# A change to a kernel

A Trainium2 kernel in Tile for eight cores. Each change is traced through the code before it is run; then its result is given, and at the end why.

## The inputs

From the reference program:

~~~python
D_MODEL = 1024
BATCH = 1
SEQ = 1024
DEPTH = 1
N_MIXERS = 2
N_META = 16
FOX_HEADS = 16
FOX_HEAD_DIM = D_MODEL // FOX_HEADS
FOX_Q_BLOCK = 128
HGRN_EXPAND = 128
HGRN_HEADS = D_MODEL // HGRN_EXPAND
HGRN_DK = HGRN_EXPAND
HGRN_DV = D_MODEL // HGRN_HEADS
HGRN_CHUNK = 64
FFN_HIDDEN = -(-8 * D_MODEL // (3 * 256)) * 256
N_FOX = (DEPTH + N_MIXERS - 1) // N_MIXERS
N_HGRN = DEPTH // N_MIXERS
EPS = 1e-6
kernel_name = "fox_hgrn2_interleaved_meta_trunk"
_drawn_inputs = setup_float32
def setup_float32(seed: int = 0) -> dict:
    key = jax.random.key(0)
    ks = jax.random.split(key, 18)
    D = D_MODEL
    nrm = lambda k, shape, fan: jax.random.normal(k, shape, jnp.float32) * fan ** -0.5
    gain = lambda k, shape: 1.0 + 0.02 * jax.random.normal(k, shape, jnp.float32)
    return {
        "x": jax.random.normal(ks[0], (BATCH, SEQ, D), jnp.float32),
        "meta_tokens": jax.random.normal(ks[1], (N_META, D), jnp.float32),
        "attn_norm": gain(ks[2], (DEPTH, D)),
        "ffn_norm": gain(ks[3], (DEPTH, D)),
        "final_norm": gain(ks[4], (D,)),
        "fox_w_in": nrm(ks[5], (N_FOX, D, 4 * D + FOX_HEADS), D),
        "fox_b_f": jax.random.uniform(ks[6], (N_FOX, FOX_HEADS), jnp.float32, 1.0, 4.0),
        "fox_q_norm": gain(ks[7], (N_FOX, FOX_HEAD_DIM)),
        "fox_k_norm": gain(ks[8], (N_FOX, FOX_HEAD_DIM)),
        "fox_w_out": nrm(ks[9], (N_FOX, D, D), D),
        "hgrn_w_in": nrm(ks[10], (N_HGRN, D, 4 * D), D),
        "hgrn_lower_bounds": 0.1 * jax.random.normal(ks[11], (DEPTH, D), jnp.float32),
        "hgrn_g_norm": gain(ks[12], (N_HGRN, HGRN_DV)),
        "hgrn_w_out": nrm(ks[13], (N_HGRN, D, D), D),
        "ffn_w_in": nrm(ks[14], (DEPTH, D, 2 * FFN_HIDDEN), D),
        "ffn_w_out": nrm(ks[15], (DEPTH, FFN_HIDDEN, D), FFN_HIDDEN),
    }
def setup_float32(seed=0):
    import zlib
    import numpy as np
    out = dict(_drawn_inputs(seed))
    spreads = {}
    factors = {'meta_tokens': 3.561,
     'attn_norm': 8.0,
     'ffn_norm': 4.117,
     'final_norm': 2.873,
     'fox_q_norm': 8.0,
     'fox_k_norm': 8.0}
    for name, (base, spread) in spreads.items():
        noise = np.random.default_rng([zlib.crc32(name.encode()), seed]).standard_normal(out[name].shape)
        drawn = base * np.exp(spread * noise) if base else spread * noise
        out[name] = __import__('jax').numpy.asarray(drawn.astype(out[name].dtype))
    for name, factor in factors.items():
        out[name] = (out[name] * factor).astype(out[name].dtype)
    return out
def setup_inputs():
    return {k: jnp.asarray(v).astype(jnp.bfloat16) for k, v in setup_float32(0).items()}
~~~

## The kernel

This version passes the check below.

~~~python
import concourse.bass as bass
import concourse.tile as tile
from concourse import mybir
BF, F16, F32 = mybir.dt.bfloat16, mybir.dt.float16, mybir.dt.float32
ACT = mybir.ActivationFunctionType
ALU = mybir.AluOpType
AX = mybir.AxisListType
D = 1024
KT = 8
NT = 8
HID = 2816
HB = 22
EPS = 1e-6
NA = 69
CS = 16.0
def input_shard_spec():
    return {}
def kernel(tc, ins, outs):
    nc = tc.nc
    pid = nc.sync.partition_id()
    x = ins["x"][0]
    meta = ins["meta_tokens"]
    w_in = ins["fox_w_in"][0]
    out = outs[0][0]
    cpool = tc.sbuf_pool(name="const", bufs=1)
    work = tc.sbuf_pool(name="work", bufs=2)
    pp = tc.psum_pool(name="psum", bufs=1)
    with cpool as cp, work as wk, pp as ps:
        def bank(dt=F32, tag="bk", bufs=6):
            return ps.tile([128, 512 if dt == F32 else 1024], dt, name=tag, tag=tag, bufs=bufs)
        xg = [cp.tile([128, 4, D], BF, name="w8", tag="w8", bufs=16) for _ in range(2)]
        xt = [xg[i // 4][:, i % 4, :] for i in range(NT)]
        def load_x(eng, i, n):
            eng.dma_start(out=xg[i // 4][:, i % 4:i % 4 + n, :],
                          in_=x[i * 128:(i + n) * 128, :].rearrange("(j p) d -> p j d", p=128))
        load_x(nc.scalar, 0, 2)
        g12 = cp.tile([8, 128], BF, name="g12")
        nc.scalar.dma_start(out=g12[:], in_=ins["attn_norm"][0].rearrange("(kt p) -> kt p", p=128))
        xm = cp.tile([16, D], BF, name="xm")
        nc.scalar.dma_start(out=xm[:], in_=meta[:, :])
        gqk = cp.tile([64, 2], BF, name="gqk")
        nc.gpsimd.dma_start(out=gqk[:, 0:1], in_=ins["fox_q_norm"][0].rearrange("(p o) -> p o", o=1))
        nc.gpsimd.dma_start(out=gqk[:, 1:2], in_=ins["fox_k_norm"][0].rearrange("(p o) -> p o", o=1))
        nc.scalar.preload_act_table_set("natural_log_exp_and_others")
        wraw = cp.tile([128, KT, 514], BF, name="wraw", tag="wraw_act")
        w_src = w_in[:, 0:4 * D].rearrange("(kt p) (s c) -> p kt s c", p=128, s=4)
        for s in range(4):
            nc.sync.dma_start(out=wraw[:, :, s * 128:(s + 1) * 128],
                              in_=w_src[:, :, s, bass.ds(pid * 128, 128)])
        load_x(nc.sync, 2, 2)
        nc.sync.dma_start(
            out=wraw[:, :, 512:514],
            in_=w_in[:, bass.ds(pid * 2 + 4 * D, 2)].rearrange("(kt p) n -> p kt n", p=128))
        bfb = cp.tile([128, 2], BF, name="bfb")
        nc.sync.dma_start(out=bfb[:], in_=ins["fox_b_f"][0:1, bass.ds(pid * 2, 2)].broadcast_to([128, 2]))
        load_x(nc.sync, 4, 2)
        load_x(nc.sync, 6, 2)
        wfi_src = ins["ffn_w_in"][0].rearrange("(kt p) n -> p kt n", p=128)
        wfo_src = ins["ffn_w_out"][0].rearrange("(b p) n -> p b n", p=128)
        wo_src = ins["fox_w_out"][0].rearrange("(kt p) n -> p kt n", p=128)
        wfi, wfo, wo = {}, [], []
        def load_wfi(b):
            if b < 20:
                for a, o in enumerate((0, HID)):
                    t = cp.tile([128, KT, 512], BF, name="w8", tag="w8", bufs=16)
                    nc.sync.dma_start(out=t[:], in_=wfi_src[:, :, o + b * 128:o + b * 128 + 512])
                    for j in range(4):
                        wfi[a, b + j] = (t, j * 128)
                return
            t = cp.tile([128, KT, 512], BF, name="w8", tag="w8", bufs=16)
            for a, o in enumerate((0, HID)):
                nc.sync.dma_start(out=t[:, :, a * 256:(a + 1) * 256], in_=wfi_src[:, :, o + 20 * 128:o + 22 * 128])
                for j in range(2):
                    wfi[a, 20 + j] = (t, a * 256 + j * 128)
        def load_rows(src, lst, b, e):
            t = cp.tile([128, 4, D], BF, name="w8", tag="w8", bufs=16)
            nc.sync.dma_start(out=t[:, 0:e - b, :], in_=src[:, b:e, :])
            lst.extend((t, j) for j in range(e - b))
        hT = [cp.tile([128, 4, D], BF, name="w8", tag="w8", bufs=16) for _ in range(2)]
        for t in hT:
            nc.vector.memset(t[:, 0, 0:1], 0.0)
        hTm = cp.tile([128, KT, 16], BF, name="hTm")
        load_wfi(0)
        load_rows(wo_src, wo, 0, 4)
        load_rows(wo_src, wo, 4, 8)
        xown = cp.tile([128, D], BF, name="xown")
        nc.sync.dma_start(out=xown[:], in_=x[bass.ds(pid * 128, 128), :])
        gffn = cp.tile([128, D], BF, name="gffn")
        nc.sync.dma_start(out=gffn[:], in_=ins["ffn_norm"][0:1, :].broadcast_to([128, D]))
        for b in range(4, HB, 4):
            load_wfi(b)
        gfin = cp.tile([128, D], BF, name="gfin")
        nc.sync.dma_start(out=gfin[:], in_=ins["final_norm"].rearrange("(o n) -> o n", o=1).broadcast_to([128, D]))
        for b in range(0, HB, 4):
            load_rows(wfo_src, wfo, b, min(HB, b + 4))
        ones_f = cp.tile([128, 128], F32, name="ones_f")
        nc.gpsimd.memset(ones_f[:], 1.0)
        ident = cp.tile([128, 128], F16, name="ident")
        identb = cp.tile([128, 128], BF, name="identb")
        for t in (ident, identb):
            nc.gpsimd.affine_select(out=t[:], in_=ones_f[:], pattern=[[-1, 128]], compare_op=ALU.is_equal,
                                    fill=0.0, base=0, channel_multiplier=1)
        neg_f = cp.tile([128, 128], F32, name="neg_f")
        nc.gpsimd.memset(neg_f[:], -1.0 / CS)
        upper = cp.tile([128, 128], F32, name="upper")
        nc.gpsimd.affine_select(out=upper[:], in_=neg_f[:], pattern=[[1, 128]], compare_op=ALU.is_ge,
                                fill=0.0, base=0, channel_multiplier=-1)
        zero_f = cp.tile([128, 128], F32, name="zero_f")
        nc.gpsimd.memset(zero_f[:], 0.0)
        mqk = cp.tile([128, 128], BF, name="mqk")
        nc.gpsimd.affine_select(out=mqk[:], in_=zero_f[:], pattern=[[-1, 128]], compare_op=ALU.is_ge,
                                fill=-1e30, base=0, channel_multiplier=1)
        mkq = cp.tile([128, 128], BF, name="mkq")
        nc.gpsimd.affine_select(out=mkq[:], in_=zero_f[:], pattern=[[1, 128]], compare_op=ALU.is_ge,
                                fill=-1e30, base=0, channel_multiplier=-1)
        expo = cp.tile([128, 4], F32, name="expo")
        nc.gpsimd.memset(expo[:], -0.5)
        def rstd(out_ap, ss_ap, n, cols):
            p = ss_ap.shape[0]
            tmp = wk.tile([128, 4], F32, name="rs_tmp", tag="rs_tmp", bufs=4)
            nc.gpsimd.tensor_scalar(out=tmp[0:p, 0:cols], in0=ss_ap, scalar1=1.0 / n, scalar2=EPS, op0=ALU.mult, op1=ALU.add)
            nc.gpsimd.tensor_tensor(out=out_ap, in0=tmp[0:p, 0:cols], in1=expo[0:p, 0:cols], op=ALU.pow)
        g1 = cp.tile([128, KT], F32, name="g1")
        fbuf = cp.tile([128, 2, 9], F32, name="fbuf")
        nc.vector.memset(fbuf[:, :, 0], 1e4)
        logf = cp.tile([128, 2, 9], F32, name="logf")
        pre = cp.tile([128, 2, 10], F32, name="pre")
        nc.vector.memset(pre[:, :, 0], 0.0)
        cneg = cp.tile([128, 2, 9], F32, name="cneg")
        vaug = cp.tile([128, 9, 130], BF, name="vaug")
        nc.vector.memset(vaug[:, :, 64:65], 1.0)
        qk = cp.tile([128, 9, 4, 72], F16, name="qk")
        nc.gpsimd.memset(qk[:, :, 0:2, 64:66], 0.0)
        nc.gpsimd.memset(qk[:, :, 0:2, 66:69], CS)
        nc.gpsimd.memset(qk[:, :, 2:4, 64:66], CS)
        kgain = cp.tile([128, 1], F32, name="kgain")
        nc.gpsimd.memset(kgain[:], 1.0)
        wg = cp.tile([128, KT, 514], F16, name="wg", tag="wg_hy")
        def gains(dst):
            pt = bank(BF)
            nc.tensor.transpose(pt[:, 0:8], g12[:], identb[0:8, 0:8])
            nc.vector.tensor_copy(dst[:], pt[:, 0:8])
        def scale_w(c0, c1):
            for kt in range(KT):
                nc.vector.tensor_scalar(out=wg[:, kt, c0:c1], in0=wraw[:, kt, c0:c1], scalar1=g1[:, kt:kt + 1], scalar2=None, op0=ALU.mult)
        qT = [cp.tile([128, 1024], F16, name=f"qT{h}", tag=f"qT{h}") for h in range(2)]
        kT = [cp.tile([128, 1024], F16, name=f"kT{h}", tag=f"kT{h}") for h in range(2)]
        kTm = cp.tile([128, 2, 16], F16, name="kTm")
        for t in (kTm, kT[0], qT[0], kT[1], qT[1]):
            nc.gpsimd.memset(t[64:128], 0.0)
        sig = cp.tile([128, 8, 128], F32, name="sig")
        obuf = cp.tile([128, 8, 128], BF, name="obuf")
        oT = cp.tile([128, 1024], BF, name="oT")
        st_ = {}
        def busy(n):
            b = bank()
            for _ in range(n):
                nc.tensor.matmul(b[:, 0:256], lhsT=identb[:], rhs=hT[0][:, 0, 0:256], start=True, stop=True)
        def tile_of(i):
            return (xm, 16) if i == 0 else (xt[i - 1], 128)
        def xT(i, kt, n=1):
            if i == 0:
                return hTm[:, kt:kt + n, :]
            return hT[kt // 4][:, kt % 4:kt % 4 + n, (i - 1) * 128:i * 128]
        def a_stat(i):
            xx, p = tile_of(i)
            junk = wk.tile([128, D], BF, name="junk", tag="junk", bufs=1)
            ss = wk.tile([128, 1], F32, name="ss", tag="ss", bufs=4)
            nc.scalar.activation(out=junk[0:p, :], in_=xx[0:p, :], func=ACT.Square, accum_out=ss[0:p, :])
            r = wk.tile([128, 3], F32, name="r", tag="r", bufs=6)
            rstd(r[0:p, 0:1], ss[0:p, :], D, 1)
            nc.gpsimd.tensor_scalar(out=r[0:p, 1:2], in0=ss[0:p, :], scalar1=EPS / D, scalar2=EPS * EPS, op0=ALU.mult, op1=ALU.add)
            nc.gpsimd.tensor_scalar(out=r[0:p, 2:3], in0=r[0:p, 0:1], scalar1=-1.0, scalar2=None, op0=ALU.mult)
            st_["r", i] = r
        def a_transpose(i):
            xx, p = tile_of(i)
            bv = bank(BF, "po", 2)[:].rearrange("p (k t) -> p k t", t=128)
            for kt in range(KT):
                nc.tensor.transpose(bv[:, kt, 0:p], xx[0:p, kt * 128:(kt + 1) * 128], identb[0:p, 0:p])
            nc.vector.tensor_copy(xT(i, 0, 4), bv[:, 0:4, 0:p])
            nc.scalar.copy(xT(i, 4, 4), bv[:, 4:8, 0:p])
        def a_projqk(i):
            p = tile_of(i)[1]
            r = st_["r", i]
            pj = bank()
            for kt in range(KT):
                nc.tensor.matmul(pj[0:p, 0:256], lhsT=xT(i, kt), rhs=wg[:, kt, 0:256], start=(kt == 0), stop=(kt == KT - 1))
            pj4 = pj[0:p, 0:256].rearrange("p (a d) -> p a d", d=64)
            sq = wk.tile([128, 4, 64], F32, name="sq", tag="sq", bufs=2)
            nc.scalar.activation(out=sq[0:p], in_=pj4, func=ACT.Square)
            s4 = wk.tile([128, 4], F32, name="s4", tag="s4", bufs=3)
            nc.vector.reduce_sum(s4[0:p, :], sq[0:p], axis=AX.X)
            r4 = wk.tile([128, 4], F32, name="r4", tag="r4", bufs=3)
            tmp = wk.tile([128, 4], F32, name="rs_tmp", tag="rs_tmp", bufs=4)
            nc.gpsimd.tensor_scalar(out=tmp[0:p, :], in0=s4[0:p, :], scalar1=1.0 / 64, scalar2=r[0:p, 1:2], op0=ALU.mult, op1=ALU.add)
            nc.gpsimd.tensor_tensor(out=r4[0:p, :], in0=tmp[0:p, :], in1=expo[0:p, :], op=ALU.pow)
            st_["p", i] = (pj4, r4)
        def a_projv(i):
            p = tile_of(i)[1]
            r = st_["r", i]
            pj = bank()
            for kt in range(KT):
                nc.tensor.matmul(pj[0:p, 0:258], lhsT=xT(i, kt), rhs=wg[:, kt, 256:514], start=(kt == 0), stop=(kt == KT - 1))
            nc.vector.tensor_scalar(out=vaug[0:p, i, :].rearrange("p (h d) -> p h d", d=65)[:, :, 0:64],
                                    in0=pj[0:p, 0:128].rearrange("p (h d) -> p h d", d=64), scalar1=r[0:p, 0:1], scalar2=None, op0=ALU.mult)
            nc.vector.scalar_tensor_tensor(out=fbuf[0:p, :, i], in0=pj[0:p, 256:258], scalar=r[0:p, 0:1], in1=bfb[0:p, :], op0=ALU.mult, op1=ALU.add)
            if i:
                nc.scalar.activation(out=sig[:, i - 1, :], in_=pj[0:p, 128:256], func=ACT.Exp, scale=r[0:p, 2:3])
        def a_norm(i):
            p = tile_of(i)[1]
            pj4, r4 = st_["p", i]
            nc.vector.tensor_tensor(out=qk[0:p, i, :, 0:64], in0=pj4, in1=r4[0:p, :].unsqueeze(2).broadcast_to([p, 4, 64]), op=ALU.mult)
        def a_logf(lo, i):
            n = i + 1 - lo
            z = fbuf[:, :, lo:i + 1]
            la = wk.tile([128, 2, 5], F32, name="la", tag="la", bufs=2)
            nc.scalar.activation(out=la[:, :, 0:n], in_=z, func=ACT.Abs)
            nc.scalar.activation(out=la[:, :, 0:n], in_=la[:, :, 0:n], func=ACT.Exp, scale=-1.0)
            nc.scalar.activation(out=la[:, :, 0:n], in_=la[:, :, 0:n], func=ACT.Ln, bias=1.0)
            nc.vector.scalar_tensor_tensor(out=logf[:, :, lo:i + 1], in0=z, scalar=0.0, in1=la[:, :, 0:n], op0=ALU.min, op1=ALU.subtract)
            for h in range(2):
                nc.vector.tensor_tensor_scan(out=pre[:, h, lo + 1:i + 2], data0=ones_f[:, 0:n], data1=logf[:, h, lo:i + 1],
                                             initial=pre[:, h, lo:lo + 1], op0=ALU.mult, op1=ALU.add)
        def a_cumsum(lo, i):
            pc = bank()
            pcv = pc[:, 0:18].rearrange("p (h a) -> p h a", h=2)[:, :, lo:i + 1]
            nc.tensor.matmul(pcv, lhsT=upper[:], rhs=logf[:, :, lo:i + 1], start=True, stop=False)
            nc.tensor.matmul(pcv, lhsT=neg_f[:], rhs=pre[:, :, lo:i + 1], start=False, stop=True)
            kc = [qk[:, lo:i + 1, 2:4, 66 + lv].rearrange("p a h -> p h a") for lv in range(3)]
            cn = cneg[:, :, lo:i + 1]
            nc.vector.tensor_copy(kc[0], pcv)
            nc.vector.tensor_tensor(out=kc[1], in0=pcv, in1=kc[0], op=ALU.subtract)
            nc.vector.tensor_tensor(out=cn, in0=pcv, in1=kc[0], op=ALU.subtract)
            nc.vector.tensor_tensor(out=kc[2], in0=cn, in1=kc[1], op=ALU.subtract)
        def a_kTm():
            nc.vector.scalar_tensor_tensor(out=kgain[0:64, :], in0=gqk[:, 0:1], scalar=0.125, in1=gqk[:, 1:2], op0=ALU.mult, op1=ALU.mult)
            pt = bank(F16)
            for h in range(2):
                nc.tensor.transpose(pt[0:NA, h * 16:(h + 1) * 16], qk[0:16, 0, 2 + h, 0:NA], ident[0:16, 0:16])
            nc.vector.tensor_scalar(out=kTm[0:NA].rearrange("p h t -> p (h t)"), in0=pt[0:NA, 0:32], scalar1=kgain[0:NA, :], scalar2=None, op0=ALU.mult)
        def a_qT(g, h):
            pt = bank(F16)
            for j in range(4):
                nc.tensor.transpose(pt[0:NA, j * 128:(j + 1) * 128], qk[:, 1 + 4 * g + j, h, 0:NA], ident[:])
            nc.scalar.copy(qT[h][0:NA, g * 512:g * 512 + 512], pt[0:NA, 0:512])
        def a_kT(g, h):
            pt = bank(F16)
            for j in range(4):
                nc.tensor.transpose(pt[0:NA, j * 128:(j + 1) * 128], qk[:, 1 + 4 * g + j, 2 + h, 0:NA], ident[:])
            nc.vector.tensor_scalar(out=kT[h][0:NA, g * 512:g * 512 + 512], in0=pt[0:NA, 0:512], scalar1=kgain[0:NA, :], scalar2=None, op0=ALU.mult)
        def gate(g):
            s = sig[:, 4 * g:4 * g + 4, :]
            nc.scalar.activation(out=s, in_=s, func=ACT.Ln, bias=1.0)
            nc.scalar.activation(out=s, in_=s, func=ACT.Exp, scale=-1.0)
        def p1(h, t0, nt):
            mx = wk.tile([128, 4, 3], F32, name="mx", tag="mx", bufs=2)
            pm = bank()
            for j in range(nt):
                i = t0 + j
                nc.tensor.matmul(pm[:, j * 16:(j + 1) * 16], lhsT=qT[h][:, i * 128:(i + 1) * 128], rhs=kTm[:, h, :], start=True, stop=True)
            nc.vector.reduce_max(mx[:, 0:nt, 0], pm[:, 0:nt * 16].rearrange("p (j k) -> p j k", k=16), axis=AX.X)
            yield
            for j in range(nt):
                i = t0 + j
                n = (i + 1) * 128
                lq = qT[h][:, i * 128:(i + 1) * 128]
                for a in range(0, n, 512):
                    e = min(n, a + 512)
                    b = bank()
                    nc.tensor.matmul(b[:, 0:e - a], lhsT=lq, rhs=kT[h][:, a:e], start=True, stop=e != n)
                    if e == n:
                        nc.tensor.matmul(b[:, e - a - 128:e - a], lhsT=identb[:], rhs=mqk[:], start=False, stop=True)
                    nc.vector.reduce_max(mx[:, j, 1 + a // 512:2 + a // 512], b[:, 0:e - a], axis=AX.X)
                    yield
            m = wk.tile([128, 4], F32, name="m", tag="m", bufs=2)
            nc.vector.reduce_max(m[:, 0:nt], mx[:, 0:nt, 0:2 + t0 // 4], axis=AX.X)
            nm = wk.tile([128, 4, 2], F16, name="nm", tag="nm", bufs=2)
            nc.vector.tensor_scalar(out=nm[:, 0:nt, 0], in0=m[:, 0:nt], scalar1=-1.0 / CS, scalar2=None, op0=ALU.mult)
            nc.vector.scalar_tensor_tensor(out=nm[:, 0:nt, 1], in0=m[:, 0:nt], scalar=-1.0 / CS, in1=nm[:, 0:nt, 0], op0=ALU.mult, op1=ALU.subtract)
            yield
            pt = bank(F16)
            for j in range(nt):
                nc.tensor.transpose(pt[64:66, j * 128:(j + 1) * 128], nm[:, j, :], ident[:])
            nc.vector.tensor_copy(qT[h][64:66, t0 * 128:(t0 + nt) * 128], pt[64:66, 0:nt * 128])
            yield
        def p2(h, t0, nt):
            v0, W = 64 * h, nt * 128
            po = bank(F32, "po", 2)
            pov = po[:].rearrange("p (i n) -> p i n", n=128)
            qc = qT[h][:, t0 * 128:t0 * 128 + W]
            n_left = [nt + t0 * nt + nt * (nt + 1) // 2]
            def pv(parts):
                for (j, w, q0, off) in parts:
                    kp = w.shape[0]
                    for i4 in range(q0 // 128, nt):
                        n_left[0] -= 1
                        nc.tensor.matmul(pov[:, i4, 0:65], lhsT=w[:, off + i4 * 128 - q0:off + i4 * 128 - q0 + 128],
                                         rhs=vaug[0:kp, j, v0:v0 + 65], start=(j == 0 and i4 == 0), stop=(n_left[0] == 0))
            b = bank()
            nc.tensor.matmul(b[0:16, 0:W], lhsT=kTm[:, h, :], rhs=qc, start=True, stop=True)
            pTm = wk.tile([16, 512], BF, name="pTm", tag="pTm", bufs=2)
            nc.scalar.activation(out=pTm[:, 0:W], in_=b[0:16, 0:W], func=ACT.Exp)
            todo = [[(0, pTm, 0, 0)]]
            yield
            per = 512 // W
            groups = [tuple(range(j, j + per)) for j in range(0, t0, per)]
            groups += [(t0,), (t0 + 1, t0 + 3), (t0 + 2,)] if nt == 4 else [(t0, t0 + 1)]
            for grp in groups:
                b = bank()
                off, parts = 0, []
                pT = wk.tile([128, 512], BF, name="pT", tag="pT", bufs=6)
                for j in grp:
                    q0 = max(0, 128 * (j - t0))
                    n = W - q0
                    diag_ = j >= t0
                    nc.tensor.matmul(b[:, off:off + n], lhsT=kT[h][:, j * 128:(j + 1) * 128], rhs=qc[:, q0:W], start=True, stop=not diag_)
                    if diag_:
                        nc.tensor.matmul(b[:, off:off + 128], lhsT=identb[:], rhs=mkq[:], start=False, stop=True)
                    parts.append((j + 1, pT, q0, off))
                    off += n
                nc.scalar.activation(out=pT[:, 0:off], in_=b[:, 0:off], func=ACT.Exp)
                todo.append(parts)
                if len(todo) > 2:
                    pv(todo.pop(0))
                yield
            for t in todo:
                pv(t)
                yield
            assert n_left[0] == 0
            dcol, d0 = (64, 0) if h == 0 else (0, 1)
            rd = wk.tile([128, 4], F32, name="rd", tag="rd", bufs=2)
            nc.vector.reciprocal(rd[:, 0:nt], pov[:, 0:nt, dcol])
            for i4 in range(nt):
                i = t0 + i4
                nc.vector.scalar_tensor_tensor(out=obuf[:, i, 64 * h:64 * h + 64], in0=pov[:, i4, d0:d0 + 64], scalar=rd[:, i4:i4 + 1],
                                               in1=sig[:, i, 64 * h:64 * h + 64], op0=ALU.mult, op1=ALU.mult)
            yield
        def o_transpose(c):
            pt = bank(BF)
            for i4 in range(4):
                nc.tensor.transpose(pt[:, i4 * 128:(i4 + 1) * 128], obuf[:, 4 * c + i4, :], identb[:])
            nc.vector.tensor_copy(oT[:, c * 512:(c + 1) * 512], pt[:, 0:512])
        def piece(g):
            return lambda: next(g)
        def emit(*steps):
            for st in steps:
                if isinstance(st, tuple):
                    g, n = st
                    if n:
                        for _ in range(n):
                            next(g)
                    else:
                        for _ in g:
                            pass
                else:
                    st()
        def mix(g, f, ng=0):
            k = 0
            while ng == 0 or k < ng:
                if next(f, StopIteration) is StopIteration:
                    return
                if next(g, StopIteration) is StopIteration:
                    return
                k += 1
        with tc.manual_schedule(engines={mybir.EngineType.PE, mybir.EngineType.DVE, mybir.EngineType.Activation, mybir.EngineType.Pool}):
            gains(g1)
            a_transpose(1)
            a_stat(1)
            a_transpose(2)
            a_stat(2)
            a_transpose(0)
            a_stat(0)
            scale_w(0, 256)
            a_projqk(0)
            a_projqk(1)
            scale_w(256, 514)
            a_transpose(3)
            a_stat(3)
            for i in range(9):
                if 1 <= i and i + 3 < 9:
                    a_transpose(i + 3)
                if i >= 2:
                    a_projqk(i)
                if i == 6:
                    a_cumsum(0, 4)
                a_projv(i)
                if i >= 1:
                    a_norm(i - 1)
                if i == 4:
                    a_logf(0, 4)
                if 1 <= i and i + 3 < 9:
                    a_stat(i + 3)
                if i == 7:
                    a_kTm()
                    a_kT(0, 0)
                    a_qT(0, 0)
            a0, b0, c0, d0, d2 = p1(0, 0, 4), p1(1, 0, 4), p1(0, 4, 4), p1(1, 4, 2), p1(1, 6, 2)
            A0, B0, C0, D0, D2 = p2(0, 0, 4), p2(1, 0, 4), p2(0, 4, 4), p2(1, 4, 2), p2(1, 6, 2)
            emit((a0, 2), lambda: a_logf(5, 8), (a0, 1), lambda: a_kT(0, 1), lambda: a_qT(0, 1), lambda: a_norm(8), (a0, 3),
                 lambda: a_cumsum(5, 8), (b0, 2), (a0, 0), (b0, 1), lambda: a_qT(1, 0), (b0, 1), lambda: gate(0),
                 (A0, 2), (b0, 2), (A0, 1), lambda: a_kT(1, 0), (b0, 0), (A0, 1), lambda: a_kT(1, 1), lambda: a_qT(1, 1))
            emit((c0, 2), (A0, 0))
            mix(B0, c0, 6)
            emit(lambda: gate(1), (c0, 1), (d0, 2), (c0, 0))
            emit((B0, 0))
            mix(C0, d0, 3)
            emit((d2, 1), (d0, 0), lambda: o_transpose(0))
            mix(C0, d2, 4)
            emit((D0, 2), (d2, 0), (D0, 2), (C0, 0), (D0, 0))
            emit((D2, 0))
            o_transpose(1)
        orow = cp.tile([128, 8, 128], BF, name="orow")
        with tc.collective(replica_groups=[list(range(8))], shared_outs=[orow[:]], sems=1) as cc:
            (recv,) = cc.sems
            inc = cc.remote_dma_broadcast_einops(orow[:], oT[:].rearrange("p (s t) -> p s t", s=8), remote_sem=recv, rearrange="R p S t -> S p R t")
            cc.wait_inc(recv, inc, acquire=[orow[:]])
        hy = cp.tile([128, 2, 2, 512], F32, name="hy", tag="wg_hy")
        h1, y = hy[:, 0], hy[:, 1]
        hg = cp.tile([128, 2, 512], BF, name="hg", tag="qT0")
        hfT = cp.tile([128, KT, 128], F16, name="hfT", tag="qT1")
        ss2 = cp.tile([128, 2, 2], F32, name="ss2")
        rr = cp.tile([128, 4], F32, name="rr")
        def square(src, k, a):
            jk = wk.tile([128, 512], BF, name="jk2", tag="jk2", bufs=1)
            nc.scalar.activation(out=jk[:], in_=src[:, a, :], func=ACT.Square, accum_out=ss2[:, k, a:a + 1])
        def row_rstd(k):
            nc.gpsimd.tensor_tensor(out=rr[:, 2:3], in0=ss2[:, k, 0:1], in1=ss2[:, k, 1:2], op=ALU.add)
            rstd(rr[:, k:k + 1], rr[:, 2:3], D, 1)
        with tc.manual_schedule(engines={mybir.EngineType.PE, mybir.EngineType.DVE, mybir.EngineType.Activation}):
            busy(16)
            for a in range(2):
                b = bank()
                for kt in range(KT):
                    nc.tensor.matmul(b[:], lhsT=orow[:, kt, :], rhs=wo[kt][0][:, wo[kt][1], a * 512:(a + 1) * 512], start=(kt == 0), stop=(kt == KT - 1))
                nc.vector.tensor_tensor(out=h1[:, a, :], in0=b[:], in1=xown[:, a * 512:(a + 1) * 512], op=ALU.add)
                square(h1, 0, a)
                nc.vector.tensor_tensor(out=hg[:, a, :], in0=h1[:, a, :], in1=gffn[:, a * 512:(a + 1) * 512], op=ALU.mult)
            busy(20)
            row_rstd(0)
            diag = wk.tile([128, 128], F16, name="diag", tag="diag", bufs=1)
            nc.vector.tensor_scalar(out=diag[:], in0=ident[:], scalar1=rr[:, 0:1], scalar2=None, op0=ALU.mult)
            for a in range(2):
                b = bank()
                for j in range(4):
                    nc.tensor.matmul(b[:, j * 128:(j + 1) * 128], lhsT=hg[:, a, j * 128:(j + 1) * 128], rhs=diag[:], start=True, stop=True)
                bv = b[:].rearrange("p (k t) -> p k t", t=128)
                if a:
                    nc.scalar.copy(hfT[:, 4:8, :], bv)
                else:
                    nc.vector.tensor_copy(hfT[:, 0:4, :], bv)
            busy(4)
        act = cp.tile([128, HB, 128], BF, name="act", tag="wraw_act")
        for b0 in range(0, HB, 4):
            n = min(4, HB - b0)
            b = (bank(), bank())
            for j in range(n):
                for a, o in enumerate((0, HID)):
                    wt, w0 = wfi[a, b0 + j]
                    for kt in range(KT):
                        nc.tensor.matmul(b[a][:, j * 128:(j + 1) * 128], lhsT=wt[:, kt, w0:w0 + 128], rhs=hfT[:, kt, :], start=(kt == 0), stop=(kt == KT - 1))
            sg = wk.tile([128, 512], F32, name="sg", tag="sg", bufs=2)
            nc.scalar.activation(out=sg[:, 0:n * 128], in_=b[0][:, 0:n * 128], func=ACT.Silu)
            nc.vector.tensor_tensor(out=act[:, b0:b0 + n, :], in0=b[1][:, 0:n * 128].rearrange("p (j t) -> p j t", t=128),
                                    in1=sg[:, 0:n * 128].rearrange("p (j t) -> p j t", t=128), op=ALU.mult)
        for a in range(2):
            b = bank()
            for k_ in range(HB):
                nc.tensor.matmul(b[:], lhsT=act[:, k_, :], rhs=wfo[k_][0][:, wfo[k_][1], a * 512:(a + 1) * 512], start=(k_ == 0), stop=(k_ == HB - 1))
            nc.vector.tensor_tensor(out=y[:, a, :], in0=b[:], in1=h1[:, a, :], op=ALU.add)
            square(y, 1, a)
        row_rstd(1)
        yo = cp.tile([128, 1024], BF, name="yo", tag="kT0")
        nc.vector.scalar_tensor_tensor(out=yo[:], in0=y.rearrange("p a n -> p (a n)"), scalar=rr[:, 1:2], in1=gfin[:], op0=ALU.mult, op1=ALU.mult)
        every = [cp.tile([128, 8, 512], BF, name="w8", tag="w8", bufs=16) for _ in range(2)]
        with tc.collective(replica_groups=[list(range(8))], shared_outs=[e[:] for e in every], sems=2) as cc:
            for a in range(2):
                inc = cc.remote_dma_broadcast_einops(every[a][:], yo[:, a * 512:(a + 1) * 512], remote_sem=cc.sems[a], repeat="R p f -> S p R f")
            for a in range(2):
                cc.wait_inc(cc.sems[a], inc, acquire=[every[a][:]])
        for a in range(2):
            nc.sync.dma_start(out=out.rearrange("(r p) f -> p r f", p=128)[:, :, a * 512:(a + 1) * 512], in_=every[a][:])
~~~

## The check

Each version is built for the chip and then run in the instruction-level simulator with its race detector on. The run must end, and the outputs must be finite and agree with the reference within bounds. A version can fail by a data race, a semaphore race, a deadlock, NaN or inf, wrong values, a read of memory that it has not written, or a refusal by the build. The simulator fills memory that was never written with NaN and refuses most reads of bytes that still belong to an earlier tile. Tile gives a tile its slot at its first write; tiles of one tag take their slots in the order in which the code first writes them, while other ready work may be reordered; a deadlock over slots is found when the kernel is built.

## Change 1, to the kernel above

~~~diff
--- before.py
+++ after.py
@@ -1,6 +1,8 @@
 import concourse.bass as bass
 import concourse.tile as tile
 from concourse import mybir
+from concourse.kernels.custom_comms.operand import DstId, remote_transfer
+from concourse.libnrt import PhysicalAddress, get_dma_mask_from_physical, logical_to_physical_core_id
 BF, F16, F32 = mybir.dt.bfloat16, mybir.dt.float16, mybir.dt.float32
 ACT = mybir.ActivationFunctionType
 ALU = mybir.AluOpType
@@ -418,14 +420,16 @@
         h1, y = hy[:, 0], hy[:, 1]
         hg = cp.tile([128, 2, 512], BF, name="hg", tag="qT0")
         hfT = cp.tile([128, KT, 128], F16, name="hfT", tag="qT1")
-        ss2 = cp.tile([128, 2, 2], F32, name="ss2")
+        ss2 = cp.tile([128, 4], F32, name="ss2")
         rr = cp.tile([128, 4], F32, name="rr")
-        def square(src, k, a):
+        def square(src, k):
             jk = wk.tile([128, 512], BF, name="jk2", tag="jk2", bufs=1)
-            nc.scalar.activation(out=jk[:], in_=src[:, a, :], func=ACT.Square, accum_out=ss2[:, k, a:a + 1])
-        def row_rstd(k):
-            nc.gpsimd.tensor_tensor(out=rr[:, 2:3], in0=ss2[:, k, 0:1], in1=ss2[:, k, 1:2], op=ALU.add)
-            rstd(rr[:, k:k + 1], rr[:, 2:3], D, 1)
+            nc.scalar.activation(out=jk[:, 0:src.shape[1]], in_=src, func=ACT.Square, accum_out=ss2[:, k:k + 1])
+        def fold(k, init):
+            nc.vector.tensor_scalar(out=rr[:, k:k + 1], in0=ss2[:, k:k + 1], scalar1=1.0 / D, scalar2=init, op0=ALU.mult, op1=ALU.add)
+        def root(k):
+            nc.scalar.activation(out=rr[:, k:k + 1], in_=rr[:, k:k + 1], func=ACT.Sqrt)
+            nc.vector.reciprocal(rr[:, k:k + 1], rr[:, k:k + 1])
         with tc.manual_schedule(engines={mybir.EngineType.PE, mybir.EngineType.DVE, mybir.EngineType.Activation}):
             busy(16)
             for a in range(2):
@@ -433,12 +437,17 @@
                 for kt in range(KT):
                     nc.tensor.matmul(b[:], lhsT=orow[:, kt, :], rhs=wo[kt][0][:, wo[kt][1], a * 512:(a + 1) * 512], start=(kt == 0), stop=(kt == KT - 1))
                 nc.vector.tensor_tensor(out=h1[:, a, :], in0=b[:], in1=xown[:, a * 512:(a + 1) * 512], op=ALU.add)
-                square(h1, 0, a)
+                if a == 0:
+                    nc.scalar.preload_act_table(ACT.Sqrt)
+                square(h1[:, a, :], a)
+                if a == 0:
+                    fold(0, EPS)
                 nc.vector.tensor_tensor(out=hg[:, a, :], in0=h1[:, a, :], in1=gffn[:, a * 512:(a + 1) * 512], op=ALU.mult)
             busy(20)
-            row_rstd(0)
+            fold(1, rr[:, 0:1])
+            root(1)
             diag = wk.tile([128, 128], F16, name="diag", tag="diag", bufs=1)
-            nc.vector.tensor_scalar(out=diag[:], in0=ident[:], scalar1=rr[:, 0:1], scalar2=None, op0=ALU.mult)
+            nc.vector.tensor_scalar(out=diag[:], in0=ident[:], scalar1=rr[:, 1:2], scalar2=None, op0=ALU.mult)
             for a in range(2):
                 b = bank()
                 for j in range(4):
@@ -462,20 +471,34 @@
             nc.scalar.activation(out=sg[:, 0:n * 128], in_=b[0][:, 0:n * 128], func=ACT.Silu)
             nc.vector.tensor_tensor(out=act[:, b0:b0 + n, :], in0=b[1][:, 0:n * 128].rearrange("p (j t) -> p j t", t=128),
                                     in1=sg[:, 0:n * 128].rearrange("p (j t) -> p j t", t=128), op=ALU.mult)
-        for a in range(2):
+        nc.scalar.preload_act_table(ACT.Sqrt)
+        yv, hv = y.rearrange("p a n -> p (a n)"), h1.rearrange("p a n -> p (a n)")
+        yo = cp.tile([128, 1024], BF, name="yo", tag="kT0")
+        cols = ((0, 512), (512, 896), (896, 1024))
+        for k, (n0, n1) in enumerate(cols):
             b = bank()
             for k_ in range(HB):
-                nc.tensor.matmul(b[:], lhsT=act[:, k_, :], rhs=wfo[k_][0][:, wfo[k_][1], a * 512:(a + 1) * 512], start=(k_ == 0), stop=(k_ == HB - 1))
-            nc.vector.tensor_tensor(out=y[:, a, :], in0=b[:], in1=h1[:, a, :], op=ALU.add)
-            square(y, 1, a)
-        row_rstd(1)
-        yo = cp.tile([128, 1024], BF, name="yo", tag="kT0")
-        nc.vector.scalar_tensor_tensor(out=yo[:], in0=y.rearrange("p a n -> p (a n)"), scalar=rr[:, 1:2], in1=gfin[:], op0=ALU.mult, op1=ALU.mult)
+                nc.tensor.matmul(b[:, 0:n1 - n0], lhsT=act[:, k_, :], rhs=wfo[k_][0][:, wfo[k_][1], n0:n1], start=(k_ == 0), stop=(k_ == HB - 1))
+            nc.vector.tensor_tensor(out=yv[:, n0:n1], in0=b[:, 0:n1 - n0], in1=hv[:, n0:n1], op=ALU.add)
+            square(yv[:, n0:n1], k)
+            nc.vector.tensor_tensor(out=hv[:, n0:n1], in0=yv[:, n0:n1], in1=gfin[:, n0:n1], op=ALU.mult)
+            fold(k, rr[:, k - 1:k] if k else EPS)
+        root(2)
+        nc.scalar.activation(out=yo[:, 0:512], in_=hv[:, 0:512], func=ACT.Copy, scale=rr[:, 2:3])
+        nc.vector.tensor_scalar(out=yo[:, 512:1024], in0=hv[:, 512:1024], scalar1=rr[:, 2:3], scalar2=None, op0=ALU.mult)
         every = [cp.tile([128, 8, 512], BF, name="w8", tag="w8", bufs=16) for _ in range(2)]
         with tc.collective(replica_groups=[list(range(8))], shared_outs=[e[:] for e in every], sems=2) as cc:
-            for a in range(2):
-                inc = cc.remote_dma_broadcast_einops(every[a][:], yo[:, a * 512:(a + 1) * 512], remote_sem=cc.sems[a], repeat="R p f -> S p R f")
-            for a in range(2):
-                cc.wait_inc(cc.sems[a], inc, acquire=[every[a][:]])
-        for a in range(2):
-            nc.sync.dma_start(out=out.rearrange("(r p) f -> p r f", p=128)[:, :, a * 512:(a + 1) * 512], in_=every[a][:])
+            for arm in tc.SwitchCoreId([mybir.EngineType.Pool], n=256):
+                rank = arm.logical % 8
+                phys = [logical_to_physical_core_id(arm.logical - rank + r, arm.node_id_4, trn_type="TRN2") for r in range(8)]
+                pa = PhysicalAddress.from_phys(phys[0], node_id=arm.node_id_4)
+                mask = [get_dma_mask_from_physical(p, phys[0]) for p in phys]
+                for a in (1, 0):
+                    cc.remote_dma_fused([remote_transfer(
+                        dst_ids=[DstId(rid=pa.rid, pnc=pa.pnc)], dma_engine_mask=mask[rank], remote_sem=cc.sems[a].sem,
+                        src=yo[:, a * 512:(a + 1) * 512], dst=every[a][:, rank, :])])
+                if rank == 0:
+                    for a in (1, 0):
+                        cc.wait_inc(cc.sems[a], sum(m.bit_count() for m in mask), acquire=[every[a][:]])
+        for a, eng in ((1, nc.sync), (0, nc.scalar)):
+            eng.dma_start(out=out.rearrange("(r p) f -> p r f", p=128)[:, :, a * 512:(a + 1) * 512], in_=every[a][:])
~~~

### Trace

1. The diff, hunk by hunk:
 - Imports: `DstId`, `remote_transfer`, `PhysicalAddress` and two core-id helpers.
 - `ss2` goes from `[128,2,2]` to `[128,4]`; `square` takes a view; `fold` and `root` replace `row_rstd`. These touch `ss2`, `rr`, `jk2`.
 - First norm: `preload_act_table(ACT.Sqrt)`, `fold(0, EPS)`, `fold(1, rr[:, 0:1])`, `root(1)`; `diag` reads `rr[:, 1:2]`.
 - Tail: a second preload; columns cut 512/384/128; `hv` rewritten as `y*gfin`; `yo` (tag `kT0`) written in halves by two engines.
 - Last collective: the broadcast becomes a send to one destination, inside `SwitchCoreId`; `wait_inc` moves under `if rank == 0`.
 - Output DMAs: half 1 on `nc.sync`, half 0 on `nc.scalar`.

2. Shapes of `square`. First norm: `src = h1[:, a, :]` has shape [128,512], so `jk[:, 0:512]` matches, and the accumulator goes to `ss2[:, 0:1]`, then `ss2[:, 1:2]`. Tail: widths 512, 384 and 128, with `ss2` columns 0, 1, 2 of four. All are inside the tiles.

3. Is the first norm's arithmetic kept? `fold(0, EPS)` gives `rr0 = ss0/1024 + 1e-6`. `fold(1, rr[:, 0:1])` gives `rr1 = ss1/1024 + rr0`, the mean of both halves plus EPS. `root(1)` takes Sqrt, then reciprocal: the same value as the power -0.5. `scalar2` as a [P,1] fp32 view beside an immediate is a legal scalar operand. `diag` reads column 1, the written one. The sum is right.

4. Does the manual schedule order these? Within it, program order on DVE is: add a=0, fold 0, hg 0, add a=1, hg 1, fold 1, reciprocal, `diag`. Activation runs preload, Square 0, Square 1, Sqrt. fold 0 waits for Square 0, which waits for add 0; fold 1 waits for Square 1; Sqrt waits for fold 1. No arrow points backwards, so there is no cycle. Same-engine reads after writes, such as reciprocal to `diag`, carry Tile's waits.

5. Is Sqrt evaluated with a wrong table? The Trainium skill, on ScalarE's activation LUTs, says that a function missing from the active set gives a wrong result with no fault, but that a load is normally placed before each activation needing one. The explicit preload selects Sqrt's set before Square, and Silu between the two norms needs its own load. The second preload stands outside a manual schedule; if it moves, the placed loads still serve the later Sqrt.

6. The tail, k=0: `b[:, 0:512]` sums 22 matmuls, start at 0 and stop at 21. `yv[:, 0:512] = b + hv`, Square into `ss2[:, 0]`, then `hv[:, 0:512] = yv*gfin`, then `rr0 = ss0/1024 + EPS`. k=1: columns 512 to 896, `rr1 = ss1/1024 + rr0`. k=2: 896 to 1024, `rr2 = ss2/1024 + rr1`. The widths total 1024. Does overwriting `hv` destroy an operand still needed? Slice k of `h1` was consumed by the add just before, and later slices are disjoint. The multiply reads `yv`, not the overwritten view. It closes. The outputs are one PSUM bank each, at most 512 fp32.

7. Reuse of `rr` and `ss2`: k=1 rewrites `rr[:, 1:2]`, which `diag` read. `diag` feeds `hfT`, which feeds `act` and these matmuls; the dependence also orders it. No stale column is consumed.

8. `yo`: `hv[:, 0:512]` times `rr[:, 2:3]` by ACT Copy, and 512:1024 by VectorE. The halves are disjoint and together cover 1024. Its first write comes after the last use of `kT[0]`, in `p1` and `p2`. The tag has one successor, and the earlier `tile()` call takes no slot by itself.

9. The send. For rank 3: `phys[0]` is the physical id of the group's core 0, `pa` its address, `mask[3]` the engines for the route from core 3. It issues two transfers, `yo[:, 512:1024]` to `every[1][:, 3, :]` and `yo[:, 0:512]` to `every[0][:, 3, :]`, both into core 0. Rank 0 does the same for row 0, rank 7 for row 7. On core 0, each `every[a]` receives eight rows of 512.

10. Counts on core 0: `sems[1]` and `sems[0]` each collect one transfer per rank. The wait is `sum(m.bit_count() for m in mask)`, one unit per engine of each mask. Two separate semaphores keep the halves apart. Whether `remote_transfer` posts exactly one per mask bit is not in the printed lines; the formula is consistent with the masks it passes, and the wait follows both local sends in the same arm, so core 0 does not block its own contribution.

11. What writes `every[a]` on core 3? Each transfer's destination is `DstId(rid=pa.rid, pnc=pa.pnc)`, and `pa` comes from `phys[0]` in every arm. No transfer in any arm names cores 1 to 7. The removed `remote_dma_broadcast_einops(every[a][:], ...)` was the only writer there.

12. Does anything on core 3 skip the read? `if rank == 0` encloses `wait_inc` alone. The last loop, `eng.dma_start(out=..., in_=every[a][:])`, stands outside the switch and the collective, so all eight cores run it: core 3 reads all 8 × 512 elements per partition of both tiles.

13. What are those bytes? `every` has tag `w8`, whose sixteen slots are used more than sixteen times: x, hT, FFN and output weights. The two slots last held weight or earlier tiles. On core 3 no write under the name `every` has come, so its bytes still belong to the earlier tile. Could `shared_outs` count as a write? It declares the tiles to the dependency tracker, which explains why the build accepts the read; the printed lines show no data put there on cores 1 to 7. If those reads were tolerated, cores 1 to 7 would store stale weights into `out`, harmless only if only core 0's output is compared.

14. Weighing. The norm rewrite and column split close. Core 0's gather looks complete. The certain defect, on every schedule, is the unconditional read of `every` on seven cores that nobody writes to. It should be met at the output DMAs as a read of another tile's bytes. The remaining doubt is whether declaring `shared_outs` hands over the bytes and only core 0 is judged.

Verdict before the run: it reads memory that it has not written, or goes out of bounds (chance of passing: 40 in 100).

### Result

The version read memory that it had not written, or went out of bounds.

~~~text
concourse.bass_interp.WorkerFailure: Worker process crashed during simulation: 4 (exit code 1)
Worker 4 raised RuntimeError: Attempt to read data for sbuf tensor w8_1786 (id: 203) accessed memory that's potentially conflicting with
- w8_134 (line 67, id: 17)
~~~

## Trying a fix

Steps 11 to 13 found this fault. Worker 4 is one of the seven cores that no transfer names; its w8_1786 (id 203) is one of the two `every` tiles, and w8_134 (line 67, id 17) is a tile from `load_wfi`. The output reads must run only on rank 0.

~~~diff
--- before.py
+++ after.py
@@ -501,4 +501,6 @@
                     for a in (1, 0):
                         cc.wait_inc(cc.sems[a], sum(m.bit_count() for m in mask), acquire=[every[a][:]])
-        for a, eng in ((1, nc.sync), (0, nc.scalar)):
-            eng.dma_start(out=out.rearrange("(r p) f -> p r f", p=128)[:, :, a * 512:(a + 1) * 512], in_=every[a][:])
+        for arm in tc.SwitchCoreId([mybir.EngineType.SP, mybir.EngineType.Activation], n=256):
+            if arm.logical % 8 == 0:
+                for a, eng in ((1, nc.sync), (0, nc.scalar)):
+                    eng.dma_start(out=out.rearrange("(r p) f -> p r f", p=128)[:, :, a * 512:(a + 1) * 512], in_=every[a][:])
~~~

Only rank 0, the destination of all sixteen transfers, now reads `every`, and its reads come after the join and wait for the announced counts. The seven other cores skip both reads. New risks are a switch over two issuing engines and an `out` left unwritten on cores 1 to 7, which fails if their outputs are compared. The count on core 0 could also be wrong, a fault so far hidden. Chance of passing: 58 in 100.

The patched version passed the check.

The run confirms that confining both output reads to rank 0 removes the fault, and that the check accepts an `out` left unwritten on cores 1 to 7; the patched version was not run on a chip. It cures the fault, keeps the send to one core and both issuing queues, and gives up only the two output stores on each of cores 1 to 7. "must run only on rank 0" is too strong: filling `every` on all cores would also remove the refused read, but doing that with the broadcast would undo the single-destination send.

## Why change 1 failed

The deciding rule, a refused read of bytes that still belong to an earlier tile, is the checker's. Before the change a like unguarded loop was safe because `remote_dma_broadcast_einops` filled `every` on all cores.

On a chip cores 1 to 7 would store stale weights; whether that harms depends on whether their `out` is separate, which is not printed (not run).

The trace in hindsight. The verdict was right. Steps 11 to 13 decided it: one destination, an unconditional read, reused slots. Step 10 has a false reason: "the wait follows both local sends in the same arm, so core 0 does not block its own contribution". By default `wait_inc` executes nothing and holds no engine, so its place among the sends blocks nothing. The increment per mask bit in step 10 rested on left-out lines, and the remark in step 13 on why the build accepts the read was a guess. The failing run settles one doubt of steps 13 and 14: `shared_outs` does not make the bytes readable on a core that receives nothing. The patched version, which stores on rank 0 alone, shows that the check accepts that.

To carry over. When a broadcast to all cores becomes a send to one core, list every later read of the destination buffer and check that each core that runs it has had the bytes it reads written, by the transfer or otherwise; moving the wait into that core's arm does not move the reads.
